# A change to a kernel

A Trainium2 kernel in raw Bass. Each change is traced through the code before it is run; then its result is given, and at the end why.

## The inputs

From the reference program:

~~~python
D_MODEL = 1024
BATCH = 1
SEQ = 256
DEPTH = 1
D_CONV = D_MODEL
CONV_WIDTH = 3
N_HEADS = 16
HEAD_DIM = 64
D_ATTN = N_HEADS * HEAD_DIM
ATTN_PATTERNS = ((128, 1), (512, 4), (2048, 16))
QB = 128
IN_COLS = 4 * D_CONV + 4 * D_ATTN + 2 * D_MODEL
EPS = 1e-6
DEPTH_2 = 2
N_MEM = 256
MAIN_W = 3 * D_MODEL // 4
N_HEADS_2 = MAIN_W // HEAD_DIM
MEM_HEADS = 4
MEM_W = D_MODEL - MAIN_W
MEM_HEAD_DIM = MEM_W // MEM_HEADS
MIX_W = MAIN_W + MEM_W
NSA_KV_HEADS = 1
NSA_KV_W = NSA_KV_HEADS * HEAD_DIM
CMP_LEN = 32
CMP_STRIDE = 16
CMP_HIDDEN = 4 * HEAD_DIM
SLC_BLOCK = 64
SLC_TOPK = 16
WINDOW = 512
NSA_Q_CHUNK = 64
FORCE_SCORE = 1.0e4
MOBA_BLOCK = 256
MOBA_TOPK = 3
MOBA_Q_CHUNK = 8
REL_BUCKETS = 32
REL_MAX_DIST = 128
D_FF = 2816
CONV_W = 3
N_A = DEPTH_2 // 2
N_B = DEPTH_2 - N_A
ALPHA = (2.0 * DEPTH_2) ** 0.25
BETA = (8.0 * DEPTH_2) ** -0.25
LN_EPS = 1e-5
NEG_INF = -1e30
TINY = 1e-30
A_IN = sum(A_IN_SIZES)
B_IN_SIZES = (MAIN_W, MEM_W)
B_IN = sum(B_IN_SIZES)
def setup_inputs(seed=0):
    out = dict(first_inputs(seed))
    for name, value in second_inputs(seed + 1).items():
        if name != "x":
            out[name + "_2"] = value
    return out
def setup_inputs(seed=0):
    import zlib
    import numpy as np
    out = dict(_drawn_inputs(seed))
    spreads = {}
    factors = {'norm_g': 3.77,
     'b_merge': 8.0,
     'final_g': 2.834,
     'a_cmp_pe_k_2': 8.0,
     'a_cmp_w1_k_2': 3.04,
     'a_cmp_w2_k_2': 3.168,
     'a_cmp_pe_v_2': 5.93,
     'a_w_mem_kv_2': 2.859,
     'b_w_mem_kv_2': 2.878,
     'ffn_conv_b_2': 8.0}
    for name, (base, spread) in spreads.items():
        noise = np.random.default_rng([zlib.crc32(name.encode()), seed]).standard_normal(out[name].shape)
        drawn = base * np.exp(spread * noise) if base else spread * noise
        out[name] = jnp.asarray(drawn.astype(out[name].dtype))
    for name, factor in factors.items():
        out[name] = (out[name] * factor).astype(out[name].dtype)
    return out
~~~

## The kernel

This version passes the check below. Parts that the changes do not touch are left out, as marked.

~~~python
from contextlib import ExitStack
import numpy as np
import concourse.bass as bass
from concourse import mybir
F32 = mybir.dt.float32
F32R = mybir.dt.float32r
BF16 = mybir.dt.bfloat16
ALU = mybir.AluOpType
ACT = mybir.ActivationFunctionType
AX = mybir.AxisListType
P = 128
T = 256
NT = T // P
D = 1024
KT = D // P
DH = 64
PAIRS1 = 8
PAIRS2 = 6
NCMP = 15
# ... lines 20 to 23 left out
TINY = 1e-30
MASKED = 1e30
NO_KEY = 1e20
BIASW = 384
RELW = 512
CAUSAL = P + T
# ... lines 30 to 32 left out
B_MIX = B_FIRST + PAIRS1 * PER1
B_KM0 = B_MIX + 3 * KT
B_NSA = B_KM0 + 2
NSA_FRONT = 12
B_PAIRS = B_NSA + NSA_FRONT
B_ROWS0 = B_PAIRS + PAIRS2 + 4
B_KM = B_ROWS0 + KT
B_FFN0 = B_KM + 2
B_VM = B_FFN0 + 3 * FT
B_MOBA = B_VM + 2
B_QK = B_MOBA + PAIRS2
# ... lines 44 to 54 stand in the diff
    def __init__(self, engine, sem, per=0):
        self.engine, self.sem, self.per, self.n, self.i = engine, sem, per, 0, 0
    def begin(self, i):
        self.i, self.n = i, 0
    def link(self, instruction):
        self.n += 1
        instruction.then_inc(self.sem, 1)
        self.engine.wait_ge(self.sem, self.i * self.per + self.n if self.per else self.n)
    def end(self):
        assert self.n == self.per, self.n
def build_program(nc, a):
    ctx = ExitStack()
    with ctx:
        def sb(name, shape, dt=F32):
            return ctx.enter_context(nc.sbuf_tensor("sb_" + name, shape, dt))
        def sem(name):
            return ctx.enter_context(nc.semaphore(name))
        bank = [ctx.enter_context(nc.psum_tensor(f"bank{n}", [P, 512], F32)) for n in range(4)]
        ysum = [ctx.enter_context(nc.psum_tensor(f"ysum{t}", [P, D], F32)) for t in range(NT)]
        bank += [ysum[t][:, n * 512:(n + 1) * 512] for t in range(NT) for n in range(2)]
        rel_rows = nc.dram_tensor("rel_rows", (2 * PAIRS2, P, RELW), F32, kind="Internal").ap()
# ... lines 76 to 87 left out
        oh, ol = mixh[:, 0], mixl[:, 0]
        memf = sb("memf", [P, KT, T])
        memh = sb("memh", [P, KT, T], F32R)
        meml = sb("meml", [P, KT, T], F32R)
        qall = gates[:, 1]
        mh = sb("mh", [P, T], F32R)
        ml = sb("ml", [P, T], F32R)
        bias = sb("bias", [P, 2, BIASW])
# ... lines 96 to 103 left out
        km = sb("km", [P, 2, T])
# ... lines 105 to 108 left out
        w2 = sb("w2", [P, 2, 2, DH])
        pe_kv = sb("pe_kv", [P, 2, 16])
        sc = sb("sc", [P, 2, 2, 512])
# ... lines 112 to 118 stand in the diff
        deng = sb("deng", [P, 12])
        rden = sb("rden", [P, 12])
        rg = sb("rg", [P, 12])
# ... lines 122 to 128 left out
        ident = sb("ident", [P, P])
        zeros = sb("zeros", [P, 512], BF16)
# ... lines 131 to 136 left out
        st = sb("st", [P, 16])
        half = sb("half", [P, 1])
        xf = pt[:, :, :, :].rearrange("p b a (s t) -> p (b a s) t", s=2)
# ... lines 140 to 145 stand in the diff
        split_h, split_l, used = sem("split_h"), sem("split_l"), sem("used")
        gains_in, kv_free = sem("gains_in"), sem("kv_free")
        mem_hl = sem("mem_split")
        consts_in, ident_up, set_up = sem("consts_in"), sem("ident_up"), sem("set_up")
# ... lines 150 to 155 left out
        S = {}
# ... lines 157 to 165 left out
        def turned_x(nm, k):
            bk = bank[(0 if nm in ("n0", "n3") else 4) + k // 2]
            return bk[:, (k % 2) * T:(k % 2 + 1) * T]
        def norm_wait(engine, nm, what, count):
            before = norms.index(nm) - first_norm.get(what, 0)
            engine.wait_ge(S[nm, what], before * per_norm[what] + count)
        for ph in ("p1", "p3", "p5", "pm3", "pm5"):
            for what in ("s", "max", "exp", "prob", "turned", "pt_act", "pt_dve", "o", "oh", "ol"):
                S[ph, what] = sem(f"{ph}_{what}")
        for ph in ("p1", "p3", "p5"):
# ... lines 176 to 179 left out
        for ph in ("p2", "f0", "f1"):
# ... lines 181 to 186 left out
            S["p3", what] = sem(f"p3_{what}")
# ... lines 188 to 314 left out
        def _(act):
            chain = Chain(act, ach)
# ... lines 317 to 319 left out
            def refill(i, b, per=RING):
                if isinstance(i, int) and b + per * i + RING >= N_BLOCKS:
                    return
                act.wait_ge(used, i * per + (b + 1))
                make_high(slot_of(b), i * (per // RING) + ((b + RING) // RING + 1))
            def norm_var(nm, centred):
                for t in range(NT):
# ... lines 327 to 329 left out
                    act.activation(sq[:, :], (z if nm != "n0" else x_tok)[:, t, :], ACT.Square,
                                   bias=st[:, 4 + t:5 + t] if centred else 0.0,
                                   accum_out=st[:, 6 + t:7 + t]).then_inc(S[nm, "var"], 1)
            def norm_high(nm, g, b):
                def high(k):
                    if k < 6:
                        norm_wait(act, nm, "xf", k + 1)
                    else:
                        norm_wait(act, nm, "xf_act", k - 5)
                    act.activation(xh[:, k, :], xf[:, k, :], ACT.Copy).then_inc(S[nm, "xh"], 1)
                for k in range(4):
                    high(k)
                norm_wait(act, nm, "turned", KT)
                for k in (6, 7):
                    if k == 7:
                        high(4)
                    act.activation(xf[:, k, :], turned_x(nm, k), ACT.Identity,
                                   scale=gbt[:, g, k:k + 1], bias=0.0 if b is None else gbt[:, b, k:k + 1]
# ... lines 348 to 359 stand in the diff
                act.activation(z[:, t, :], x_tok[:, t, :], ACT.Square,
                               accum_out=st[:, 6 + t:7 + t]).then_inc(S["n0", "var"], 1)
# ... lines 362 to 364 left out
            norm_high("n0", 0, None)
            make_high(2, 1)
            act.wait_ge(consts_in, 16 * 7)
            act.activation(bmh[:, :, :], bm[:, :, :], ACT.Copy, scale=0.5).then_inc(ach, 1)
            chain.n += 1
            act.wait_ge(ach, chain.n)
            for k in range(KT - 1):
                refill(0, k)
            act.wait_ge(used, B_FIRST)
            act.activation(v_all[:, 1, :], ysum[1][:, :], ACT.Copy).then_inc(v_up[0], 1)
            refill(0, KT - 1)
            def first(i):
# ... lines 377 to 417 left out
                act.activation(gates[:, 1, bass.ds(i, 1), :], bank[2][:, 0:T].unsqueeze(1), ACT.Tanh,
                               scale=0.5, bias=bmh[:, 1, bass.ds(i, 1)]).then_inc(S["p1", "free_act"], 1)
# ... lines 420 to 440 left out
            def memory_keys(b):
                act.wait_ge(used, b + 2)
                for n in range(2):
                    act.activation(km[:, n, :], bank[2 + n][:, 0:T], ACT.Copy).then_inc(kv_free, 1)
# ... lines 445 to 447 left out
            norm_high("n1", 1, None)
            memory_keys(B_KM0)
            refill(0, B_KM0 + 1)
            def pt_evac(ph, want, dst, src):
                act.wait_ge(S[ph, "turned"], want)
                act.activation(dst, src, ACT.Copy).then_inc(S[ph, "pt_act"], 1)
            def o_high(ph, i, j, b):
# ... lines 455 to 477 stand in the diff
            refill(0, b)
            act.wait_ge(used, b + 2)
            act.activation(ks2[0:DH, :], bank[1][0:DH, 0:T], ACT.Copy).then_inc(S["p3", "free_act"], 1)
            act.activation(ks2[DH:P, :], bank[1][0:DH, 0:T], ACT.Copy).then_inc(S["p3", "free_act"], 1)
            act.activation(kw2[0:DH, :], bank[1][DH:P, 0:T], ACT.Copy).then_inc(S["p3", "free_act"], 1)
            act.activation(kw2[DH:P, :], bank[1][DH:P, 0:T], ACT.Copy).then_inc(S["p3", "free_act"], 1)
            act.wait_ge(S["p3", "blk"], 1)
            act.activation(blkh[:, :, :, :], blk[:, :, :, :], ACT.Copy).then_inc(S["p3", "blkh"], 1)
            refill(0, b + 1)
            refill(0, b + 2)
            act.wait_ge(S["p3", "gate_in"], 1)
# ... lines 489 to 526 stand in the diff
            finish("pm3", B_ROWS0)
            norm_var("n2", True)
# ... lines 529 to 533 left out
            def ffn(ph, layer, b0):
                def base(i):
                    act.activation(t_a[:, :], bank[0][:, 0:T], ACT.Identity,
                                   bias=convf[:, layer, bass.ds(i, 1), 3], scale=convf[:, layer, bass.ds(i, 1), 2]
# ... lines 538 to 541 left out
                def high(i):
                    act.wait_ge(S[ph, "m"], i + 1)
                    act.activation(mh[:, :], t_c[:, :], ACT.Copy).then_inc(S[ph, "mh"], 1)
# ... lines 545 to 577 left out
            def moba(i):
# ... lines 579 to 583 left out
                act.wait_ge(used, b + 2)
                act.activation(k_s[:, :], bank[1][:, 0:T], ACT.Copy).then_inc(S["p5", "free_act"], 1)
# ... lines 586 to 596 left out
            for n in range(2):
                act.wait_ge(used, b + 1 + n)
                act.activation(qall[:, PAIRS2 + n, :], bank[n][:, 0:T], ACT.Copy, scale=-0.125
# ... lines 600 to 605 stand in the diff
            norm_high("n4", 6, 7)
            refill(0, B_FFN1 - 1)
# ... lines 608 to 610 left out
        def _(dve):
            chain = Chain(dve, dch)
# ... lines 613 to 616 left out
            def refill(i, b, per=RING):
                if isinstance(i, int) and b + per * i + RING >= N_BLOCKS:
                    return
                make_low(slot_of(b), i * per + (b + RING + 1))
            def low(dst, src, high, s):
                dve.tensor_tensor(dst, src, high, ALU.subtract).then_inc(s, 1)
# ... lines 623 to 642 left out
            def norm_sum(nm, last_block, alpha, centred, x_from, fill=()):
# ... lines 644 to 674 left out
                for t in range(NT):
                    norm_wait(dve, nm, "rstd", t + 1)
                    if centred:
                        norm_wait(dve, nm, "mean", t + 1)
                        dve.tensor_scalar(z[:, t, :], z[:, t, :], st[:, 4 + t:5 + t],
                                          st[:, 10 + t:11 + t], ALU.add, ALU.mult).then_inc(S[nm, "z"], 1)
                    else:
                        norm_wait(dve, nm, "sum", t + 1)
                        dve.tensor_scalar(z[:, t, :], z[:, t, :], st[:, 10 + t:11 + t], None,
                                          ALU.mult).then_inc(S[nm, "z"], 1)
                    if t == NT - 1:
                        for b in fill:
                            refill(0, b)
            def score_min(ph, branch, h, src, guard):
                dve.sem_inc(seen, 1)
                for t in range(NT):
                    c = branch * 4 + h * 2 + t
                    keys = slice(P, T) if t == 0 else slice(0, T)
# ... lines 693 to 703 stand in the diff
                low(ol[:, bass.ds(j, 1), :], bank[b][:, 0:T].unsqueeze(1), oh[:, bass.ds(j, 1), :].bitcast(F32),
                    S[ph, "ol"])
            dve.memset(mx[:, :], 0.0).then_inc(set_up, 1)
            dve.memset(relb[32:33, :], MASKED).then_inc(set_up, 1)
            dve.memset(t_g[:, :], 0.0).then_inc(set_up, 1)
            dve.memset(t_f[:, :], 0.0).then_inc(S["p1", "free_dve"], 5)
            dve.memset(t_e[:, :], 0.0).then_inc(S["p1", "free_act"], 5)
            for t in range(NT):
                norm_wait(dve, "n0", "rstd", t + 1)
                dve.tensor_scalar(z[:, t, :], x_tok[:, t, :], st[:, 10 + t:11 + t], None,
                                  ALU.mult).then_inc(S["n0", "z"], 1)
# ... lines 715 to 799 left out
            def part_a(i, b):
# ... lines 801 to 810 left out
                dve.scalar_tensor_tensor(out=ml[:, :], in0=t_c[:, :], scalar=0.5, in1=mh[:, :].bitcast(F32),
                                         op0=ALU.mult, op1=ALU.subtract).then_inc(S["p2", "ml"], 1)
# ... lines 813 to 820 left out
                part_a(i + 1, i * RING + (B_MIX + 5))
                refill(i, B_MIX + 4)
# ... lines 823 to 854 stand in the diff
            chain.link(dve.memset(blk[:, :, :, :], 0.0))
            for s in range(2):
                for par in range(2):
                    src = bank[0][s * DH:(s + 1) * DH, 0:T].rearrange("p (n l) -> p l n", l=16)
                    for lo in range(2):
                        dst = blk[par * DH:(par + 1) * DH, s, 8 * lo:8 * lo + 8, 0:NCMP]
                        taps = pe_kv[par * DH:(par + 1) * DH, s, 8 * lo:8 * lo + 8].unsqueeze(2)
# ... lines 862 to 871 left out
            dve.wait_ge(used, b + 4)
# ... lines 873 to 875 left out
            dve.tensor_copy(v_s[:, :, :], vg[:, :, 0:P]).then_inc(S["p3", "free_dve"], 1)
            dve.wait_ge(S["p3", "free_act"], 5)
            dve.tensor_scalar(g_nsa[:, :, :], t_c[:, 72:144].rearrange("p (t g) -> p t g", t=NT), 0.5, 0.5,
                              ALU.mult, ALU.add).then_inc(S["p3", "gate"], 1)
            for n in range(3, NSA_FRONT):
                refill(0, b + n)
# ... lines 882 to 899 stand in the diff
                        dve.wait_ge(S["p3", "s"], i * 4 + (2 * br + h + 1))
                        score_min("p3", br, h, bank[2 * br + h], NO_KEY)
                for h in range(2):
                    for t in range(NT):
                        c = 8 + 2 * h + t
                        first_key = (P if t == 0 else 0) + CMP_LEN - 1
                        dve.tensor_tensor_reduce(
# ... lines 907 to 940 stand in the diff
            finish("pm3", B_ROWS0)
            norm_sum("n2", B_KM - 1, ALPHA, True, "n1", fill=[B_KM - 1, B_KM])
            norm_x("n2", 2, 3)
            refill(0, B_KM + 1)
            def ffn(ph, layer, b0):
                cf = Chain(dve, dchf[layer], 1)
                def taps(i):
# ... lines 948 to 952 left out
                    dve.scalar_tensor_tensor(out=t_a[:, 2:T], in0=bank[0][:, 0:T - 2],
                                             scalar=convf[:, layer, bass.ds(i, 1), 0], in1=t_a[:, 2:T],
                                             op0=ALU.mult, op1=ALU.add).then_inc(S[ph, "free_a"], 1)
# ... lines 956 to 987 left out
            def moba(i):
                b = B_QK + 2 * i
                refill(0, b)
                if i:
                    dve.wait_ge(S["p5", "turned"], 2 * i)
                    dve.tensor_copy(pt[:, 0, 1, 0:CAUSAL], bank[6][:, 0:CAUSAL]).then_inc(S["p5", "pt_dve"], 1)
# ... lines 994 to 1000 left out
                dve.wait_ge(S["p5", "exp"], i * 4 + 4)
                chain.link(dve.tensor_scalar(deng[:, 0:4], den[:, 0:4], TINY, None, ALU.max))
                chain.link(dve.reciprocal(rden[:, 0:4], deng[:, 0:4]))
                for h in range(2):
                    scale_probs("p5", 0, h, rden)
            for i in range(PAIRS2):
                moba(i)
            refill(0, B_ROWS1 - 2)
# ... lines 1009 to 1015 stand in the diff
            refill(0, B_FFN1 - 1)
            ffn("f1", 1, B_FFN1)
            norm_sum("n5", N_BLOCKS - 1, ALPHA, True, "n4")
        @block.tensor
        def _(pe):
            def stationary(slot, out, mov_h, mov_l):
                for k in range(KT):
                    pe.matmul(out, wh[slot][:, k, :], mov_h(k), start=k == 0, stop=False)
                    pe.matmul(out, wh[slot][:, k, :], mov_l(k), start=False, stop=False)
                    last = pe.matmul(out, wl[slot][:, k, :], mov_h(k), start=False, stop=k == KT - 1)
                last.then_inc(used, 1)
            def two_stationary(b, nm):
                ready(b + 2)
                for k in range(KT):
                    x_ready(nm)(k)
                    for n in range(2):
# ... lines 1032 to 1034 left out
                        last = pe.matmul(out, wl[s][:, k, :], xh[:, k, :], start=False, stop=k == KT - 1)
                        if k == KT - 1:
                            last.then_inc(used, 1)
            def wide(slot, part, bk, sh, sl, each=None):
                for t in range(NT):
                    out = bk[:, t * T:(t + 1) * T]
                    for j in range(KT // 2):
                        k = part * KT // 2 + j
                        th, tl = sh[:, k, t * P:(t + 1) * P], sl[:, k, t * P:(t + 1) * P]
                        hw = wh[slot][:, 2 * j:2 * j + 2, :].rearrange("p k c -> p (k c)")
                        lw = wl[slot][:, 2 * j:2 * j + 2, :].rearrange("p k c -> p (k c)")
                        pe.matmul(out, th, hw, start=k == 0 and t == 0, stop=False)
                        pe.matmul(out, th, lw, start=False, stop=False)
                        last = pe.matmul(out, tl, hw, start=False, stop=k == KT - 1 and t == NT - 1)
                last.then_inc(used, 1)
# ... lines 1050 to 1053 left out
            def row(slot, th, tl, start, stop, half=None):
                for t in range(NT):
                    for n in range(2):
# ... lines 1057 to 1061 left out
                        last = pe.matmul(out, tl[:, t * P:(t + 1) * P], hw, start=False, stop=stop)
# ... lines 1063 to 1065 left out
            def ready(b):
                pe.wait_ge(split_l, b)
# ... lines 1068 to 1071 left out
            def turn_x(nm, t):
                norm_wait(pe, nm, "z", t + 1)
                for k in range(KT):
                    ins = pe.transpose(turned_x(nm, k)[:, t * P:(t + 1) * P], z[:, t, k * P:(k + 1) * P], ident[:, :])
                    if t == NT - 1:
                        ins.then_inc(S[nm, "turned"], 1)
            def scores(out, q, k, h, s=None, keep=False):
                r = slice(h * DH, (h + 1) * DH)
                for t in range(NT):
                    last = pe.matmul(out[:, s384(t)], q[r, t * P:(t + 1) * P], k[r, 0:(t + 1) * P],
                                     start=True, stop=True)
                if s is not None:
                    last.then_inc(s, 1)
            def turn_p(out, p, s):
                for c in range(3):
                    last = pe.transpose(out[:, c * P:(c + 1) * P], p[:, c * P:(c + 1) * P], ident[:, :])
                last.then_inc(s, 1)
            def pv(h, v, p, start, stop):
                r = slice(h * DH, (h + 1) * DH)
                pe.matmul(bank[7][r, 0:T], v(0), p[:, 0:T], start=start, stop=False)
# ... lines 1092 to 1100 stand in the diff
                row(slot_of(k), xh[:, k, :], xl[:, k, :], k == 0, k == KT - 1)
            pe.wait_ge(consts_in, 16 * 7)
            pe.wait_ge(set_up, 5)
# ... lines 1104 to 1144 left out
            with pe.Fori(0, KT - 1) as i:
                ready(i * RING + (B_MIX + 3))
                pe.wait_ge(S["p2", "free_a"], i + 1)
                mix(0, slot_of(B_MIX + 2), bank[0])
                ready(i * RING + (B_MIX + 4))
                pe.wait_ge(S["p2", "ml"], i + 1)
# ... lines 1151 to 1157 stand in the diff
                for n in range(2):
                    ready(b + n + 1)
                    stationary(slot_of(b + n), bank[2 + n][:, 0:T], lambda k: memh[:, k, :], lambda k: meml[:, k, :])
                    turn_x(nm, n)
            pe.wait_ge(mem_l, 1)
            memory_keys(B_KM0, "n1")
# ... lines 1164 to 1171 left out
            for s in range(2):
                out = bank[3][0:16, s * T:(s + 1) * T]
                for q in range(4):
# ... lines 1175 to 1177 left out
                    for j in range(4):
                        l2 = 4 * q + j
                        hw = wh[sl][:, 2 * j:2 * j + 2, :].rearrange("p k c -> p (k c)")
                        lw = wl[sl][:, 2 * j:2 * j + 2, :].rearrange("p k c -> p (k c)")
                        pe.matmul(out, blkh[:, s, l2, :], hw, start=l2 == 0, stop=False)
                        pe.matmul(out, blkh[:, s, l2, :], lw, start=False, stop=False)
# ... lines 1184 to 1202 stand in the diff
                    n = 2 * s + hf
# ... lines 1204 to 1210 stand in the diff
                          start=hf == 0, stop=hf == 1)
            for hf in range(2):
# ... lines 1213 to 1224 stand in the diff
                            r = slice(h * DH, (h + 1) * DH)
                            for t in range(NT):
# ... lines 1227 to 1249 stand in the diff
                        pe.wait_ge(S["p3", "pt_dve"], i * 3 + 3)
                    pv(h, lambda t: v_s[:, t, DH:P], pt[:, 1, h, :], False, False)
                    last = pe.matmul(bank[7][h * DH:(h + 1) * DH, 0:T], vc[0:NCMP, :], ptc[0:NCMP, h, :],
                                     start=False, stop=True)
# ... lines 1254 to 1267 stand in the diff
                    for kk in range(NT):
                        for t in range(NT):
                            last = pe.transpose(bank[2 + h][:, (kk * NT + t) * P:(kk * NT + t + 1) * P],
                                                pr[:, 0, h, t * T + kk * P:t * T + (kk + 1) * P], ident[:, :])
# ... lines 1272 to 1280 stand in the diff
            def finish(ph, main, r0, half):
                def rows(*ks):
                    for k in ks:
# ... lines 1284 to 1305 stand in the diff
                two_stationary(b0, nm)
                open_banks(ph)
                with pe.Fori(0, FT - 1) as i:
                    ready(i * RING + (b0 + 3))
                    pe.wait_ge(S[ph, "free_a"], i + 1)
                    stationary(slot_of(b0 + 2), bank[0][:, 0:T], xm, xml)
# ... lines 1312 to 1320 left out
            norm_wait(pe, "n3", "mean", 1)
# ... lines 1322 to 1325 left out
            for n in range(4):
                b = B_MOBA + n
                ready(b + 1)
                for j in range(2):
# ... lines 1330 to 1333 left out
                    for t in range(NT):
# ... lines 1335 to 1337 left out
                        last = pe.matmul(bank[5 + t][:, :], xl[:, k, tok], hw, start=False, stop=k == KT - 1)
# ... lines 1339 to 1387 left out
def _columns(w, c0, width=P):
    k = w.shape[0] // P
    part = w.reshape(k, P, -1)[:, :, c0:c0 + width]
    return part.transpose(1, 0, 2)
def _stream(v):
    blocks = []
    def add(x):
        blocks.append(np.ascontiguousarray(x).reshape(P, KT * P))
# ... lines 1396 to 1413 left out
    aw = v["a_w_in_2"][0]
# ... lines 1415 to 1420 left out
    def wide(w):
        t = _columns(w, 0, T)
        return [t[:, n * 4:(n + 1) * 4] for n in range(t.shape[1] // 4)]
# ... lines 1424 to 1427 left out
    for t in wide(np.concatenate([aw[:, vs:vs + hd], aw[:, vw:vw + hd], aw[:, g:g + 36],
                                  np.zeros((D, P - 36), aw.dtype)], axis=1)):
        add(t)
    for w1 in (v["a_cmp_w1_k_2"][0], v["a_cmp_w1_v_2"][0]):
# ... lines 1432 to 1441 stand in the diff
        add(_columns(kv_b, n * P))
    def ffn(layer):
# ... lines 1444 to 1446 left out
    for t in wide(kv_b[:, T:2 * T]):
# ... lines 1448 to 1523 left out
~~~

## The check

Each version is built for the chip and then run in the instruction-level simulator with its race detector on. The run must end, and the outputs must be finite and agree with the reference within bounds. A version can fail by a data race, a semaphore race, a deadlock, NaN or inf, wrong values, a read of memory that it has not written, or a refusal by the build. The simulator fills memory that was never written with NaN and refuses most reads of bytes that still belong to an earlier tile. The race detector takes semaphore waits and drains, with what follows from them, as order. Queue order serves between TensorE's matmuls and transposes, except in the row-tile case below; on another engine it does not order a compute instruction's write after an earlier compute instruction's read, whatever the distance. It also counts as data races, when nothing orders them, two engines on one PSUM bank and 32-partition quadrant, reads included; two matmuls from different row tiles of one tiling mode into one bank and quadrant; and two Pool instructions in which different Q7 cores both read or both write the same 16 partitions, the cores being counted from each operand's start partition. A wait on an engine's compute instruction covers its earlier compute instructions. Most reads of SBUF or PSUM bytes last written under another tensor's name are refused, padding included.

## Change 1, to the kernel above

~~~diff
--- before.py
+++ after.py
@@ -44,11 +44,10 @@
 B_ROWS1 = B_QK + 2 * PAIRS2 + 2
 B_FFN1 = B_ROWS1 + KT
 N_BLOCKS = B_FFN1 + 3 * FT
-FILLERS = 4
-def query_block(i):
-    return 2 * i if i <= FILLERS else i + FILLERS
-def filler_block(n):
-    return 2 * n + 1
+QUERY_BLOCK = (0, 1, 3, 5, 6, 7)
+FILL_BLOCK = (2, 4, 8, 9)
+PAIR_BANK = (5, 6, 4, 5, 6, 6, 6, 6, 6, 6)
+WARM_UP = 12
 def slot_of(b):
     return b % RING
 class Chain:
@@ -112,7 +111,7 @@
         pr = sb("pr", [P, 2, 2, 512])
         pt = sb("pt", [P, 2, 2, 512])
         scc = sb("scc", [P, 2, NT, 16])
-        prc = sb("prc", [P, 2, NT, 16])
+        prc = [sb(f"prc{n}", [P, 2, NT, 16]) for n in range(2)]
         ptc = sb("ptc", [16, 2, T])
         mx = sb("mx", [P, 12])
         den = sb("den", [P, 12])
@@ -140,6 +139,7 @@
         blk = pt[:, 0, 0, :].rearrange("p (s l n) -> p s l n", s=2, l=16)
         onehot = sc[0:33, 0, 0, :]
         hid_rows = sc[0:16, 1, 1, :]
+        prs = [pr, z[:, :, :].rearrange("p b (h c) -> p b h c", h=2)]
         v_all = z
         sq = pr[:, 0, :, :].rearrange("p h c -> p (h c)")
         landed = [sem(f"landed{n}") for n in range(RING)]
@@ -348,12 +348,12 @@
                                    ).then_inc(S[nm, "xf_act"], 1)
                 for k in range(5, KT):
                     high(k)
-            def exps(ph, i, branch, h, sizes, causal=True):
+            def exps(ph, i, branch, h, sizes, causal=True, to=pr):
                 for t in range(NT):
                     c = branch * 4 + h * 2 + t
                     cols = s384(t) if causal else slice(t * T, (t + 1) * T)
                     src = sc[:, branch, h, cols] if causal else bank[h][:, cols]
-                    act.activation(pr[:, branch, h, cols], src, ACT.Exp, bias=mx[:, c:c + 1], scale=-1.0,
+                    act.activation(to[:, branch, h, cols], src, ACT.Exp, bias=mx[:, c:c + 1], scale=-1.0,
                                    accum_out=den[:, c:c + 1]).then_inc(S[ph, "exp"], 1)
             for t in range(NT):
                 act.wait_ge(x_in[t], 16)
@@ -455,23 +455,25 @@
                 act.wait_ge(S[ph, "o"], i + 1)
                 act.activation(oh[:, bass.ds(j, 1), :], bank[b][:, 0:T].unsqueeze(1), ACT.Copy
                                ).then_inc(S[ph, "oh"], 1)
+            def memory_exps(ph, j):
+                for h in range(2):
+                    act.wait_ge(S[ph, "max"], 2 * j + h + 1)
+                    exps(ph, j, 0, h, None, causal=False)
             def finish(ph, r0):
-                def memory_exps(j):
-                    for h in range(2):
-                        act.wait_ge(S[ph, "max"], 2 * j + h + 1)
-                        exps(ph, j, 0, h, None, causal=False)
-                memory_exps(0)
+                if ph == "pm3":
+                    pt_evac(ph, 1, pt[:, 0, 0, :], bank[2][:, :])
                 refill(0, r0)
-                pt_evac(ph, 1, pt[:, 0, 0, :], bank[2][:, :])
                 refill(0, r0 + 1)
-                o_high(ph, 0, PAIRS2, 0)
+                if ph != "pm3":
+                    pt_evac(ph, 1, pt[:, 0, 0, :], bank[2][:, :])
                 refill(0, r0 + 2)
+                o_high(ph, 0, PAIRS2, 2)
+                memory_exps(ph, 1)
                 refill(0, r0 + 3)
-                memory_exps(1)
                 refill(0, r0 + 4)
                 pt_evac(ph, 3, pt[:, 0, 0, :], bank[2][:, :])
                 refill(0, r0 + 5)
-                o_high(ph, 1, PAIRS2 + 1, 0)
+                o_high(ph, 1, PAIRS2 + 1, 2)
                 refill(0, r0 + 6)
             b = B_NSA
             act.wait_ge(used, b + 1)
@@ -489,38 +491,53 @@
             act.activation(t_c[:, 72:144], t_c[:, 0:72], ACT.Tanh, scale=0.5).then_inc(S["p3", "free_act"], 1)
             refills(b + 3, 9)
             def queries(i):
-                n = query_block(i)
+                n = QUERY_BLOCK[i]
                 act.wait_ge(used, B_PAIRS + n + 1)
-                act.activation(qall[:, i, :], bank[5 + n % 2][:, 0:T], ACT.Copy, scale=-0.125
+                act.activation(qall[:, i, :], bank[PAIR_BANK[n]][:, 0:T], ACT.Copy, scale=-0.125
                                ).then_inc(S["p3", "q"], 1)
                 refill(0, B_PAIRS + n)
             queries(0)
             act.wait_ge(S["p3", "hid_in"], 1)
             act.activation(hid[:, :, :, :], bank[3][:, 0:64].rearrange("p (s h n) -> p s h n", s=2, h=2),
                            ACT.Gelu_apprx_tanh).then_inc(S["p3", "hid"], 1)
-            refill(0, B_PAIRS + filler_block(0))
+            queries(1)
             act.wait_ge(S["p3", "w2"], 1)
             act.activation(kc2[0:DH, :], bank[3][0:DH, 128:144], ACT.Copy).then_inc(S["p3", "cmp"], 1)
             act.activation(kc2[DH:P, :], bank[3][0:DH, 128:144], ACT.Copy).then_inc(S["p3", "cmp"], 1)
             act.activation(vc[:, :], bank[3][0:16, 192:256], ACT.Copy).then_inc(S["p3", "cmp"], 1)
-            def nsa(i):
-                for br in range(2):
-                    for h in range(2):
-                        act.wait_ge(S["p3", "max"], i * 12 + (br * 4 + 2 * h + 2))
-                        exps("p3", i, br, h, None)
+            refill(0, B_PAIRS + FILL_BLOCK[0])
+            def branch_exps(i, br):
+                for h in range(2):
+                    act.wait_ge(S["p3", "max"], i * 12 + (br * 4 + 2 * h + 2))
+                    exps("p3", i, br, h, None, to=prs[i % 2])
+            def compressed_exps(i):
                 act.wait_ge(S["p3", "max"], i * 12 + 12)
                 for h in range(2):
                     for t in range(NT):
                         c = 8 + 2 * h + t
-                        act.activation(prc[:, h, t, 0:NCMP], scc[:, h, t, 0:NCMP], ACT.Exp,
+                        act.activation(prc[i % 2][:, h, t, 0:NCMP], scc[:, h, t, 0:NCMP], ACT.Exp,
                                        bias=mx[:, c:c + 1], scale=-1.0, accum_out=den[:, c:c + 1]
                                        ).then_inc(S["p3", "exp"], 1)
+            branch_exps(0, 0)
+            branch_exps(0, 1)
+            compressed_exps(0)
+            queries(2)
+            refill(0, B_PAIRS + FILL_BLOCK[1])
+            norm_wait(act, "n1", "x", 2)
+            def nsa(i):
                 if i + 1 < PAIRS2:
-                    queries(i + 1)
-                pt_evac("p3", i * 5 + 1, pt[:, 0, 0, 0:CAUSAL], bank[0][:, 0:CAUSAL])
-                pt_evac("p3", i * 5 + 2, pt[:, 0, 1, 0:CAUSAL], bank[1][:, 0:CAUSAL])
-                if i + 1 < FILLERS:
-                    refill(0, B_PAIRS + filler_block(i + 1))
+                    branch_exps(i + 1, 0)
+                else:
+                    memory_exps("pm3", 0)
+                pt_evac("p3", i * 5 + 1, pt[:, 0, 0, 0:CAUSAL], bank[4][:, 0:CAUSAL])
+                pt_evac("p3", i * 5 + 2, pt[:, 0, 1, 0:CAUSAL], bank[5][:, 0:CAUSAL])
+                if i + 1 < PAIRS2:
+                    branch_exps(i + 1, 1)
+                    compressed_exps(i + 1)
+                if i + 3 < PAIRS2:
+                    queries(i + 3)
+                elif i + 1 < PAIRS2:
+                    refill(0, B_PAIRS + FILL_BLOCK[i - 1])
                 o_high("p3", i, i, 7)
             for i in range(PAIRS2):
                 nsa(i)
@@ -600,6 +617,7 @@
                                ).then_inc(S["p5", "free_act"], 1)
                 refill(0, b + n)
             pt_evac("p5", 2 * PAIRS2 - 1, pt[:, 0, 0, 0:CAUSAL], bank[5][:, 0:CAUSAL])
+            memory_exps("pm5", 0)
             o_high("p5", PAIRS2 - 1, PAIRS2 - 1, 7)
             finish("pm5", B_ROWS1)
             norm_var("n4", True)
@@ -693,11 +711,11 @@
                     dve.tensor_tensor_reduce(sc[:, branch, h, s384(t)], src[:, s384(t)], bias[:, h, keys],
                                              1.0, guard, ALU.add, ALU.min, mx[:, c:c + 1]
                                              ).then_inc(S[ph, "max"], 1)
-            def scale_probs(ph, branch, h, factor, causal=True):
+            def scale_probs(ph, branch, h, factor, causal=True, p=pr):
                 for t in range(NT):
                     c = branch * 4 + h * 2 + t
                     cols = s384(t) if causal else slice(t * T, (t + 1) * T)
-                    dve.tensor_scalar(pr[:, branch, h, cols], pr[:, branch, h, cols],
+                    dve.tensor_scalar(p[:, branch, h, cols], p[:, branch, h, cols],
                                       factor[:, c:c + 1], None, ALU.mult).then_inc(S[ph, "prob"], 1)
             def o_low(ph, i, j, b):
                 dve.wait_ge(S[ph, "oh"], i + 1)
@@ -823,32 +841,36 @@
             norm_sum("n1", B_KM0 - 1, 1.0, False, None, fill=[B_KM0 - 1, B_KM0])
             norm_x("n1", 1, None)
             refill(0, B_KM0 + 1)
+            def memory_softmax(ph, j):
+                for h in range(2):
+                    dve.wait_ge(S[ph, "s"], 2 * j + h + 1)
+                    dve.tensor_reduce(mx[:, 2 * h:2 * h + 2],
+                                      bank[h][:, :].rearrange("p (t c) -> p t c", t=NT), AX.X, ALU.min
+                                      ).then_inc(S[ph, "max"], 1)
+            def memory_probs(ph, j):
+                dve.wait_ge(S[ph, "exp"], 4 * j + 4)
+                chain.link(dve.reciprocal(rden[:, 0:4], den[:, 0:4]))
+                for h in range(2):
+                    scale_probs(ph, 0, h, rden, causal=False)
             def finish(ph, r0):
-                def softmax(j):
-                    for h in range(2):
-                        dve.wait_ge(S[ph, "s"], 2 * j + h + 1)
-                        dve.tensor_reduce(mx[:, 2 * h:2 * h + 2],
-                                          bank[h][:, :].rearrange("p (t c) -> p t c", t=NT), AX.X, ALU.min
-                                          ).then_inc(S[ph, "max"], 1)
-                    dve.wait_ge(S[ph, "exp"], 4 * j + 4)
-                    chain.link(dve.reciprocal(rden[:, 0:4], den[:, 0:4]))
-                    for h in range(2):
-                        scale_probs(ph, 0, h, rden, causal=False)
                 def transposed(j):
                     dve.wait_ge(S[ph, "turned"], 2 * j + 2)
                     dve.tensor_copy(pt[:, 0, 1, :], bank[3][:, :]).then_inc(S[ph, "pt_dve"], 1)
-                softmax(0)
+                if ph == "pm3":
+                    transposed(0)
                 refill(0, r0)
-                transposed(0)
                 refill(0, r0 + 1)
-                o_low(ph, 0, PAIRS2, 0)
+                if ph != "pm3":
+                    transposed(0)
                 refill(0, r0 + 2)
+                o_low(ph, 0, PAIRS2, 2)
+                memory_softmax(ph, 1)
+                memory_probs(ph, 1)
                 refill(0, r0 + 3)
-                softmax(1)
                 refill(0, r0 + 4)
                 transposed(1)
                 refill(0, r0 + 5)
-                o_low(ph, 1, PAIRS2 + 1, 0)
+                o_low(ph, 1, PAIRS2 + 1, 2)
                 refill(0, r0 + 6)
             b = B_NSA
             dve.wait_ge(used, b + 1)
@@ -882,18 +904,17 @@
             dve.tensor_copy(hid_rows, bank[3][0:16, :]).then_inc(S["p3", "hid_out"], 1)
             dve.wait_ge(S["p3", "gate"], 1)
             def filler(i):
-                bk = bank[5 + filler_block(i) % 2]
-                dve.wait_ge(used, B_PAIRS + filler_block(i) + 1)
+                n = FILL_BLOCK[i]
+                bk = bank[PAIR_BANK[n]]
+                dve.wait_ge(used, B_PAIRS + n + 1)
                 if i < 2:
                     dve.tensor_scalar(qall[:, PAIRS2 + i, :], bk[:, 0:T], -0.125, None, ALU.mult
                                       ).then_inc(S["p3", "fill"], 1)
                 elif i == 3:
                     dve.tensor_copy(vm[:, :, :], bk[:, :].rearrange("p (t c) -> p t c", t=NT)
                                     ).then_inc(S["p3", "fill"], 1)
-                refill(0, B_PAIRS + filler_block(i))
-            refill(0, B_PAIRS)
-            filler(0)
-            def nsa(i):
+                refill(0, B_PAIRS + n)
+            def branch_mins(i):
                 dve.wait_ge(S["p3", "bias_in"], i * 16 + 16)
                 for br in range(2):
                     for h in range(2):
@@ -907,34 +928,54 @@
                             scc[:, h, t, 0:NCMP], bank[h][:, CAUSAL + 16 * t:CAUSAL + 16 * t + NCMP],
                             bias[:, h, first_key:first_key + CMP_STRIDE * (NCMP - 1) + 1:CMP_STRIDE],
                             1.0, NO_KEY, ALU.add, ALU.min, mx[:, c:c + 1]).then_inc(S["p3", "max"], 1)
+            def branch_probs(i, n):
                 gate = g_nsa[:, :, i * 6:i * 6 + 6].rearrange("p t (h r) -> p r h t", r=3)
-                for n, r in enumerate((1, 2, 0)):
-                    c = slice(4 * n, 4 * n + 4)
-                    dve.wait_ge(S["p3", "exp"], i * 12 + 4 * n + 4)
-                    chain.link(dve.tensor_scalar(deng[:, c], den[:, c], TINY, None, ALU.max))
-                    chain.link(dve.reciprocal(rden[:, c], deng[:, c]))
-                    chain.link(dve.tensor_tensor(rg[:, c].rearrange("p (h t) -> p h t", h=2),
-                                                 rden[:, c].rearrange("p (h t) -> p h t", h=2),
-                                                 gate[:, r], ALU.mult))
+                c = slice(4 * n, 4 * n + 4)
+                dve.wait_ge(S["p3", "exp"], i * 12 + 4 * n + 4)
+                chain.link(dve.tensor_scalar(deng[:, c], den[:, c], TINY, None, ALU.max))
+                chain.link(dve.reciprocal(rden[:, c], deng[:, c]))
+                chain.link(dve.tensor_tensor(rg[:, c].rearrange("p (h t) -> p h t", h=2),
+                                             rden[:, c].rearrange("p (h t) -> p h t", h=2),
+                                             gate[:, (1, 2, 0)[n]], ALU.mult))
+                for h in range(2):
                     if n < 2:
-                        for h in range(2):
-                            scale_probs("p3", n, h, rg)
-                for h in range(2):
+                        scale_probs("p3", n, h, rg, p=prs[i % 2])
+                        continue
                     for t in range(NT):
                         c = 8 + 2 * h + t
-                        dve.tensor_scalar(prc[:, h, t, 0:NCMP], prc[:, h, t, 0:NCMP], rg[:, c:c + 1], None,
-                                          ALU.mult).then_inc(S["p3", "prob"], 1)
+                        dve.tensor_scalar(prc[i % 2][:, h, t, 0:NCMP], prc[i % 2][:, h, t, 0:NCMP],
+                                          rg[:, c:c + 1], None, ALU.mult).then_inc(S["p3", "prob"], 1)
+            refill(0, B_PAIRS + QUERY_BLOCK[0])
+            refill(0, B_PAIRS + QUERY_BLOCK[1])
+            filler(0)
+            branch_mins(0)
+            for n in range(2):
+                branch_probs(0, n)
+            refill(0, B_PAIRS + QUERY_BLOCK[2])
+            filler(1)
+            branch_probs(0, 2)
+            def nsa(i):
                 if i + 1 < PAIRS2:
-                    refill(0, B_PAIRS + query_block(i + 1))
+                    branch_mins(i + 1)
+                    for n in range(2):
+                        branch_probs(i + 1, n)
+                else:
+                    memory_softmax("pm3", 0)
                 for h in range(2):
                     dve.wait_ge(S["p3", "turned"], i * 5 + (3 + h))
-                    dve.tensor_copy(pt[:, 1, h, 0:CAUSAL], bank[2 + h][:, 0:CAUSAL]
+                    dve.tensor_copy(pt[:, 1, h, 0:CAUSAL], bank[4 + h][:, 0:CAUSAL]
                                     ).then_inc(S["p3", "pt_dve"], 1)
                 dve.wait_ge(S["p3", "turned"], i * 5 + 5)
                 dve.tensor_copy(ptc[0:NCMP, :, :], bank[4][0:NCMP, :].rearrange("p (h t) -> p h t", h=2)
                                 ).then_inc(S["p3", "pt_dve"], 1)
-                if i + 1 < FILLERS:
-                    filler(i + 1)
+                if i + 1 < PAIRS2:
+                    branch_probs(i + 1, 2)
+                else:
+                    memory_probs("pm3", 0)
+                if i + 3 < PAIRS2:
+                    refill(0, B_PAIRS + QUERY_BLOCK[i + 3])
+                elif i + 1 < PAIRS2:
+                    filler(i - 1)
                 o_low("p3", i, i, 7)
             for i in range(PAIRS2):
                 nsa(i)
@@ -1009,7 +1050,9 @@
             refill(0, B_ROWS1 - 1)
             dve.wait_ge(S["p5", "turned"], 2 * PAIRS2)
             dve.tensor_copy(pt[:, 0, 1, 0:CAUSAL], bank[6][:, 0:CAUSAL]).then_inc(S["p5", "pt_dve"], 1)
+            memory_softmax("pm5", 0)
             o_low("p5", PAIRS2 - 1, PAIRS2 - 1, 7)
+            memory_probs("pm5", 0)
             finish("pm5", B_ROWS1)
             norm_sum("n4", B_FFN1 - 1, ALPHA, True, "n3")
             norm_x("n4", 6, 7)
@@ -1092,9 +1135,14 @@
                 return pe.matmul(bank[7][r, P:T], v(1), p[:, T:CAUSAL], start=False, stop=stop)
             def values(i, h):
                 return lambda t: v_all[:, t, i * P + h * DH:i * P + (h + 1) * DH]
+            pe.wait_ge(set_up, 5)
+            for n in range(WARM_UP):
+                pe.matmul(bank[4][:, :], zeros[:, 0:P], zeros[:, :], start=True, stop=True)
             pe.wait_ge(ident_up, 1)
-            for t in range(NT):
-                turn_x("n0", t)
+            turn_x("n0", 0)
+            turn_x("n0", 1)
+            for n in range(WARM_UP // 3):
+                pe.matmul(bank[4][:, :], zeros[:, 0:P], zeros[:, :], start=True, stop=True)
             for k in range(KT):
                 ready(k + 1)
                 x_ready("n0")(k)
@@ -1151,7 +1199,7 @@
                 row(slot_of(B_MIX + 3), mh, ml, False, False)
                 ready(i * RING + (B_MIX + 5))
                 mix(1, slot_of(B_MIX + 4), bank[1])
-            ready(B_NSA)
+            ready(B_KM0)
             pe.wait_ge(S["p2", "ml"], KT)
             row(slot_of(B_KM0 - 1), mh, ml, False, True, S["n1", "half"])
             def memory_keys(b, nm):
@@ -1184,19 +1232,13 @@
                         last = pe.matmul(out, blkl[:, s, l2, :], hw, start=False, stop=l2 == 15)
                     last.then_inc(used, 1)
             def pair_block(n):
-                bk = bank[5 + n % 2]
                 ready(B_PAIRS + n + 1)
-                if n == 9:
-                    pe.wait_ge(S["p3", "fill"], 3)
-                elif n >= 2 and n % 2 == 0:
-                    pe.wait_ge(S["p3", "q"], n // 2)
-                elif n in (3, 5):
-                    pe.wait_ge(S["p3", "fill"], n // 2)
-                if n in (5, 7):
-                    wide(slot_of(B_PAIRS + n), (n - 5) // 2, bk, memh, meml)
+                bk = bank[PAIR_BANK[n]]
+                if n >= 8:
+                    wide(slot_of(B_PAIRS + n), n - 8, bk, memh, meml)
                 else:
                     stationary(slot_of(B_PAIRS + n), bk[:, 0:T], xm, xml)
-            pair_block(query_block(0))
+            pair_block(QUERY_BLOCK[0])
             pe.wait_ge(S["p3", "hid_out"], 1)
             for s in range(2):
                 for hf in range(2):
@@ -1204,7 +1246,7 @@
                     last = pe.transpose(bank[3][:, n * 16:(n + 1) * 16], hid_rows[:, n * P:(n + 1) * P],
                                         ident[0:16, 0:16])
             last.then_inc(S["p3", "hid_in"], 1)
-            pair_block(filler_block(0))
+            pair_block(QUERY_BLOCK[1])
             pe.wait_ge(S["p3", "hid"], 1)
             for hf in range(2):
                 pe.matmul(bank[3][0:DH, 128:144], w2[:, 0, hf, :], hid[:, 0, hf, :],
@@ -1213,12 +1255,15 @@
                 last = pe.matmul(bank[3][0:16, 192:256], hid[:, 1, hf, :], w2[:, 1, hf, :],
                                  start=hf == 0, stop=hf == 1)
             last.then_inc(S["p3", "w2"], 1)
+            pair_block(FILL_BLOCK[0])
             pe.wait_ge(fa, 5)
             pe.wait_ge(fd, 1)
             pe.wait_ge(S["p3", "cmp"], 3)
-            def nsa(i):
+            def pair_scores(i):
                 q = qall[:, i, :]
                 pe.wait_ge(S["p3", "q"], i + 1)
+                if i:
+                    pe.wait_ge(S["p3", "max"], 12 * i)
                 for br, keys in enumerate((ks2, kw2)):
                     for h in range(2):
                         if br == 0:
@@ -1227,23 +1272,50 @@
                                 pe.matmul(bank[h][:, CAUSAL + 16 * t:CAUSAL + 16 * t + NCMP],
                                           q[r, t * P:(t + 1) * P], kc2[r, 0:NCMP], start=True, stop=True)
                         scores(bank[2 * br + h], q, keys, h, S["p3", "s"])
+            def pair_turn(i, br):
+                for h in range(2):
+                    pe.wait_ge(S["p3", "prob"], i * 12 + (4 * br + 2 * h + 2))
+                    turn_p(bank[4 + h], prs[i % 2][:, br, h, :], S["p3", "turned"])
+            pair_scores(0)
+            pair_block(QUERY_BLOCK[2])
+            pe.wait_ge(S["p3", "q"], 2)
+            pair_block(FILL_BLOCK[1])
+            def memory_scores(ph, j):
+                for h in range(2):
+                    r = slice(h * DH, (h + 1) * DH)
+                    for t in range(NT):
+                        last = pe.matmul(bank[h][:, t * T:(t + 1) * T],
+                                         qall[r, PAIRS2 + j, t * P:(t + 1) * P], km[r, j, :],
+                                         start=True, stop=True)
+                    last.then_inc(S[ph, "s"], 1)
+            def nsa(i):
                 if i + 1 < PAIRS2:
-                    pair_block(query_block(i + 1))
-                for br in range(2):
-                    for h in range(2):
-                        pe.wait_ge(S["p3", "prob"], i * 12 + (4 * br + 2 * h + 2))
-                        turn_p(bank[2 * br + h], pr[:, br, h, :], S["p3", "turned"])
+                    pair_scores(i + 1)
+                else:
+                    pe.wait_ge(S["p3", "max"], 12 * PAIRS2)
+                    pe.wait_ge(S["p3", "fill"], 1)
+                    memory_scores("pm3", 0)
+                if i == 0:
+                    pe.wait_ge(S["p3", "fill"], 1)
+                    pe.wait_ge(S["p3", "q"], 3)
+                pair_turn(i, 0)
+                if i == 0:
+                    pe.wait_ge(S["p3", "fill"], 2)
+                    pair_block(QUERY_BLOCK[3])
+                elif i < PAIRS2 - 1:
+                    pe.wait_ge(S["p3", "q"], min(i + 3, PAIRS2))
+                    pair_block(QUERY_BLOCK[i + 3] if i + 3 < PAIRS2 else FILL_BLOCK[i - 1])
+                pe.wait_ge(S["p3", "pt_act"], i * 2 + 2)
+                pair_turn(i, 1)
                 pe.wait_ge(S["p3", "prob"], i * 12 + 12)
+                pe.wait_ge(S["p3", "pt_dve"], i * 3 + 1)
                 for h in range(2):
                     for t in range(NT):
                         last = pe.matmul(bank[4][0:NCMP, h * T + t * P:h * T + (t + 1) * P],
-                                         prc[:, h, t, 0:NCMP], ident[:, :], start=True, stop=True)
+                                         prc[i % 2][:, h, t, 0:NCMP], ident[:, :], start=True, stop=True)
                 last.then_inc(S["p3", "turned"], 1)
-                if i + 1 < FILLERS:
-                    pair_block(filler_block(i + 1))
                 if i:
                     pe.wait_ge(S["p3", "ol"], i)
-                pe.wait_ge(S["p3", "pt_act"], i * 2 + 2)
                 for h in range(2):
                     pv(h, lambda t: v_s[:, t, 0:DH], pt[:, 0, h, :], True, False)
                     if h == 0:
@@ -1254,14 +1326,6 @@
                 last.then_inc(S["p3", "o"], 1)
             for i in range(PAIRS2):
                 nsa(i)
-            def memory_scores(ph, j):
-                for h in range(2):
-                    r = slice(h * DH, (h + 1) * DH)
-                    for t in range(NT):
-                        last = pe.matmul(bank[h][:, t * T:(t + 1) * T],
-                                         qall[r, PAIRS2 + j, t * P:(t + 1) * P], km[r, j, :],
-                                         start=True, stop=True)
-                    last.then_inc(S[ph, "s"], 1)
             def memory_turn(ph, j):
                 for h in range(2):
                     pe.wait_ge(S[ph, "prob"], 4 * j + 2 * h + 2)
@@ -1272,9 +1336,11 @@
                     last.then_inc(S[ph, "turned"], 1)
             def memory_out(ph, j):
                 for h in range(2):
-                    pe.wait_ge(S[ph, "pt_act" if h == 0 else "pt_dve"], j + 1)
+                    pe.wait_ge(S[ph, "pt_act"], j + 1)
+                    if h == 1:
+                        pe.wait_ge(S[ph, "pt_dve"], j + 1)
                     for kk in range(NT):
-                        last = pe.matmul(bank[0][h * DH:(h + 1) * DH, 0:T],
+                        last = pe.matmul(bank[2][h * DH:(h + 1) * DH, 0:T],
                                          vm[:, kk, j * P + h * DH:j * P + (h + 1) * DH],
                                          pt[:, 0, h, kk * T:(kk + 1) * T], start=kk == 0, stop=kk == 1)
                 last.then_inc(S[ph, "o"], 1)
@@ -1284,22 +1350,24 @@
                         ready(r0 + k + 1)
                         row(slot_of(r0 + k), oh[:, k, :], ol[:, k, :], k == 0, k == KT - 1,
                             half if k == KT - 1 else None)
+                if ph == "pm3":
+                    memory_turn(ph, 0)
                 pe.wait_ge(S[main, "ol"], PAIRS2)
                 rows(0, 1)
-                memory_turn(ph, 0)
+                if ph != "pm3":
+                    memory_turn(ph, 0)
                 rows(2)
                 memory_out(ph, 0)
-                rows(3)
+                memory_scores(ph, 1)
+                rows(3, 4)
                 pe.wait_ge(S[ph, "ol"], 1)
-                memory_scores(ph, 1)
-                rows(4, 5)
                 memory_turn(ph, 1)
+                rows(5)
+                memory_out(ph, 1)
                 rows(6)
-                memory_out(ph, 1)
                 pe.wait_ge(S[ph, "ol"], 2)
                 rows(7)
             pe.wait_ge(S["p3", "fill"], 3)
-            memory_scores("pm3", 0)
             finish("pm3", "p3", B_ROWS0, S["n2", "half"])
             memory_keys(B_KM, "n2")
             def ffn(ph, b0, nm):
@@ -1432,10 +1500,8 @@
         for t in wide(w1):
             add(t)
     fill = [_columns(aw, qm), _columns(aw, qm + P)] + wide(kv_a[:, T:2 * T])
-    for i in range(PAIRS2):
-        add(_columns(aw, i * P))
-        if i < FILLERS:
-            add(fill[i])
+    for n in range(len(PAIR_BANK)):
+        add(fill[FILL_BLOCK.index(n)] if n in FILL_BLOCK else _columns(aw, QUERY_BLOCK.index(n) * P))
     for k in range(KT):
         add(v["a_w_out_2"][0][k * P:(k + 1) * P])
     for n in range(2):
~~~

### Trace

1. Hunks in diff order.
 - Constants: QUERY_BLOCK, FILL_BLOCK, PAIR_BANK, WARM_UP.
 - Buffers: `prc` becomes two tiles; `prs = [pr, z view]`.
 - ScalarE: `exps` takes `to=`. `memory_exps` is hoisted and `finish` reordered, with output from bank 2. `queries` uses PAIR_BANK. `nsa` runs the exps of pair i+1. p5 gains an early `memory_exps("pm5", 0)`.
 - VectorE: `scale_probs` takes `p=`; `memory_softmax`/`memory_probs`, `branch_mins`/`branch_probs`, fillers and `nsa` are pipelined; `pm5` softmax moves ahead of the last `o_low`.
 - TensorE: warm-up matmuls in bank 4; `ready(B_KM0)`; `pair_block` loses its waits; `pair_scores`/`pair_turn` use banks 0-3 and 4-5; `finish` is reordered.
 - Host: stream order.

2. Stream order. Blocks 0..9 become q0,q1,f0,q2,f1,q3,q4,q5,f2,f3. PE issues 0,1,2, scores, 3,4, then 5,6,7 in nsa(0..2) through `QUERY_BLOCK[i + 3]`, and 8,9 in nsa(3), nsa(4) through `FILL_BLOCK[i - 1]`. `wide(..., n - 8, ...)` gives parts 0 and 1 of the pair at 8,9. ACT refills 0,1,2,3,4,5,...,9, and DVE the same. All three walks agree.

3. Warm-up. Is `zeros` written? PE waits `set_up` 5, the full count the passing kernel waits for before its later work. DVE prints three of those increments; the other two writers are left out. Bank 4 is next written by PE itself in `row(... k == 0 ...)`, and the n0 transposes use banks 0-3. Operands are bf16 [128,128] and [128,512] into 2 KiB, which is legal.

4. `ready(B_NSA)` to `ready(B_KM0)`. The row reads block B_KM0-1, which needs split_l = B_KM0. `memory_keys` has `ready(b + n + 1)` for its own blocks. Enough.

5. PSUM banks of pair blocks, with the old waits gone. Block 0 uses bank 5 and block 1 bank 6, as before. Block 2 uses bank 4: PE has already passed `hid_out` and `hid`, which stand after DVE's `v_s` copy and ACT's tanh, so earlier front reads are over. Block 3 (bank 5) needs q0 read: `pair_scores(0)` waits q 1. Block 4 (bank 6) has `wait q 2`. In nsa(0), the turns into banks 4,5 need f0 and q2 read: fill 1 and q 3 are waited. Block 5 (bank 6) has fill 2. Block 6 waits q 4, block 7 q 5, block 8 q 6; block 9 accumulates onto 8. Every reuse has its wait.

6. Turn banks within nsa(i). `pair_turn(i,0)` fills 4,5 and ACT evacuates both. `pt_act` i*2+2 precedes `pair_turn(i,1)`. DVE copies 4 then 5. Compressed transposes into bank 4 wait `pt_dve` i*3+1. Could the next trip's turns meet the `ptc` copy? The retained wait `pt_dve` i*3+3 stands before the second `pv`, so no. Bank 7 is held by `ol` i.

7. Score banks 0-3. `pair_scores(i+1)` waits max 12*(i+1). Pair i makes 8 branch and 4 compressed increments, 12, so all its reads have ended. Bank 3's earlier use is closed by `cmp` 3.

8. Probability buffers. Pair i+1 writes `prs[(i+1)%2]` and `prc[(i+1)%2]`, last read by PE for pair i-1. ACT waits max of pair i+1, DVE waited s of pair i+1, and PE issued those scores after nsa(i-1)'s turns. The path holds for i=1, 3 and 4. In nsa(5), `memory_exps("pm3",0)` writes `pr`, last read for pair 4; pair 5 sits in z. Its max follows PE's `memory_scores`, issued after nsa(4).

9. z as buffer. The view is [P,2,2,512], 2*1024 floats, under the same tensor name. The last readers of z from n1 are the PE transposes, which ACT is past through later `used` waits, and whatever makes `x`. ACT waits `norm_wait(act, "n1", "x", 2)` before pair 1's exps. Lines producing `x` are left out; with NT = 2, a count of 2 fits one increment per token tile. For n2, z is rewritten only after rows that PE issues after its pair-5 turns.

10. Small statistics. Does `branch_mins(i+1)` overwrite `mx`, `sc`, `scc` under ACT's reads of pair i? DVE has waited exp i*12+12 in `branch_probs(i,2)`. Does ACT overwrite `den` before DVE reads it? ACT waits max of i+1, issued after those reads. For `rg`, the linked `deng` instruction's own wait covers the earlier scalings before `rg` is written. `rden` at memory j=1 follows exp 8, which follows max 3, later than j=0's scalings.

11. Deadlock walk, nsa(0). PE scores pair 1; DVE mins; ACT exps branch 0, then needs turned 1,2. PE `pair_turn(0,0)` needs prob 4, q 3, fill 1, all produced in the prelude. Block 5 is made by the refill of block 2 (the p2 loop consumes three blocks per trip, so RING is 3), also prelude. ACT evacuates and does branch 1; DVE finishes probs, then copies on turned 3,4; of this trip's work PE needed only `pt_act` 2 for those. Then turned 5, `ptc`, pv, `o`, `oh`, `ol`. No cycle.
 nsa(3): block 8 needs refill 5 from nsa(0), and `filler(2)` waits on block 8 issued in the same trip. nsa(5): scores, softmax, exps, turns, `memory_probs`; it closes.

12. `finish`, pm3. `memory_turn(0)` writes banks 2,3, whose scores were read at max 72. Rows write 4-7 after `pt_dve` 18, fill 3 and ol 6. `memory_out` writes bank 2 for both halves: both halves now follow `pt_act` j+1, and the second also `pt_dve`. Scores 1 write banks 0,1 after prob 4, beyond the exp reads. `ol` 1 precedes `memory_turn(1)` into bank 2. ACT's refill r0+2 needs row 2, issued before `memory_out(0)`; rows 3,4 come from refills r0, r0+1. Row 5 needs refill r0+2 and row 6 refill r0+3, both in place. Rows 6 and 7 follow ol 1 and 2.

13. pm5. DVE's `turned` 12 wait stands before `memory_softmax`, so ACT's write of `pr` is after the last p5 turn. PE's p5 tail is left out; the `ol` 6 wait that could conflict is printed in `finish`, where the new order expects it. Nothing printed makes `memory_scores("pm5", 0)` need the last `ol`.

14. Space and names: `prc` adds 256 bytes per partition. Helpers are defined before their first call on each engine.

15. No fault follows from the printed lines. The riskiest new access is ACT's exp of pair 1 into z while n1's token copy may still read it; `norm_wait(act, "n1", "x", 2)` closes it, its count resting on left-out lines. The forecast is a pass, with a data race as the likeliest alternative.

Verdict before the run: it passes the check (chance of passing: 83 in 100).

### Result

The version passed the check.

## Why change 1 passed

A near version failed with a data race:

~~~text
PsumBankConflict: PSUM bank conflict (core 0): Activation READ(ysum1) and the earlier PE WRITE(ysum1) both use PSUM bank 7, partitions 0-31, and nothing orders them: the earlier instruction is PE instruction #3201 and engine Activation is only synchronized with PE instructions through #3189.
Prior Instruction I-4512 :  PE Matmult out=[dt.float32@ysum1_set+512:[[1024, 128], [1, 512]]] in=[dt.float32r@sb_wh2_set+512:[[1024, 128], [1, 512]], dt.float32r@sb_mixl_set+128:[[4096, 128], [1, 128]]] start_tensor_calc=False stop_tensor_calc=False tile_size=(128, 128) tile_position=(0, 0)  update:S[used]++1
[cut]
~~~

From that version to this one:

~~~diff
--- before.py
+++ after.py
@@ -461,7 +461,10 @@
                     exps(ph, j, 0, h, None, causal=False)
             def finish(ph, r0):
+                if ph == "pm3":
+                    pt_evac(ph, 1, pt[:, 0, 0, :], bank[2][:, :])
                 refill(0, r0)
                 refill(0, r0 + 1)
-                pt_evac(ph, 1, pt[:, 0, 0, :], bank[2][:, :])
+                if ph != "pm3":
+                    pt_evac(ph, 1, pt[:, 0, 0, :], bank[2][:, :])
                 refill(0, r0 + 2)
                 o_high(ph, 0, PAIRS2, 2)
@@ -854,7 +857,10 @@
                     dve.wait_ge(S[ph, "turned"], 2 * j + 2)
                     dve.tensor_copy(pt[:, 0, 1, :], bank[3][:, :]).then_inc(S[ph, "pt_dve"], 1)
+                if ph == "pm3":
+                    transposed(0)
                 refill(0, r0)
                 refill(0, r0 + 1)
-                transposed(0)
+                if ph != "pm3":
+                    transposed(0)
                 refill(0, r0 + 2)
                 o_low(ph, 0, PAIRS2, 2)
@@ -1345,6 +1351,10 @@
                         row(slot_of(r0 + k), oh[:, k, :], ol[:, k, :], k == 0, k == KT - 1,
                             half if k == KT - 1 else None)
+                if ph == "pm3":
+                    memory_turn(ph, 0)
+                pe.wait_ge(S[main, "ol"], PAIRS2)
                 rows(0, 1)
-                memory_turn(ph, 0)
+                if ph != "pm3":
+                    memory_turn(ph, 0)
                 rows(2)
                 memory_out(ph, 0)
@@ -1353,5 +1363,4 @@
                 pe.wait_ge(S[ph, "ol"], 1)
                 memory_turn(ph, 1)
-                pe.wait_ge(S[main, "ol"], PAIRS2)
                 rows(5)
                 memory_out(ph, 1)
~~~

The weakest place is the hand-over of bank 7 from the last NSA pair to the output rows. `row` accumulates into the `ysum` banks 4 to 7, and bank 7 also holds pair 5's output. ScalarE reads it in `o_high("p3", i, i, 7)` and VectorE in `o_low("p3", i, i, 7)`. This version keeps `pe.wait_ge(S[main, "ol"], PAIRS2)` before `rows(0, 1)`. The sixth `ol` follows `oh`, so both reads have ended before row 0 writes.

In the near version that wait stood only before `rows(5)`. The message names a PE write at `ysum1_set+512`, which is bank 7, taking `mixl` at offset 128. That is row 0's second token tile. ScalarE was ordered only through #3189 and the write is #3201. The gap of 12 is one row: two token tiles, two halves, three products. So #3189 is likely the last value matmul, which increments `S["p3", "o"]`, and the reader is likely `o_high` of pair 5.

The deciding rule is in the stated check and in the Trainium skill's PSUM page: two engines may not touch one bank and quadrant at once, reads included.

The trace in hindsight. The forecast was right. Step 12 decided it with "Rows write 4-7 after pt_dve 18, fill 3 and ol 6": 3 * 6 = 18 and `PAIRS2` = 6, as the code has. Step 15 ranked the exp into `z` as riskiest, but the near version broke at bank 7, a risk step 12 had already closed. Step 9 rested on the left-out lines that increment `x`, step 3 on two unseen `set_up` increments, and step 13 on the unseen PE tail of p5. The pass settles these for the simulator's check only; their behaviour on a chip is not run.

To carry over. When output rows are interleaved with a softmax tail, check that the wait for the last reader of each shared PSUM bank stands before the first row that writes it, not merely before a later row.
